# A change to a kernel

A Trainium2 kernel in Tile. Each change is traced through the code before it is run; then its result is given, and at the end why.

## The inputs

From the reference program:

~~~python
D_MODEL = 1024
BATCH = 1
SEQ = 256
DEPTH = 2
CHUNK = 64
PLE_DIM = 256
N_BRANCH = 4
LN_EPS = 1e-5
DEEPNORM_ALPHA = (2 * DEPTH) ** 0.25
DEEPNORM_BETA = (8 * DEPTH) ** -0.25
SB_HEADS = 4
SB_HEAD_DIM = 64
SB_BLOCK = 128
SB_W = SB_HEADS * SB_HEAD_DIM
SG_GROUPS = 4
SG_GROUP_DIM = 64
SG_CHUNK = 128
SG_W = SG_GROUPS * SG_GROUP_DIM
CA_HEADS = 4
CA_HEAD_DIM = 64
CA_LEFT_CHUNKS = 8
CA_BAND = (CA_LEFT_CHUNKS + 1) * CHUNK
CA_REL_MAX = 256
CA_REL_SIZE = (CHUNK - 1) + CA_REL_MAX + 1
CA_W = CA_HEADS * CA_HEAD_DIM
SSD_HEADS = 8
SSD_HEAD_DIM = 64
SSD_GROUPS = 2
SSD_HPG = SSD_HEADS // SSD_GROUPS
SSD_STATE = 64
SSD_CONV = 4
SSD_CHUNK = CHUNK
SSD_INNER = SSD_HEADS * SSD_HEAD_DIM
SSD_CONV_DIM = SSD_INNER + 2 * SSD_GROUPS * SSD_STATE
D_FF = 2816
N_EXPERTS = 8
TOP_K = 2
D_FF_EXPERT = 3584
N_DENSE = (DEPTH + 1) // 2
N_MOE = DEPTH // 2
COLS_A = 3 * SB_W
COLS_B = 2 * SG_W
COLS_C = 3 * CA_W
COLS_D = SSD_INNER + SSD_CONV_DIM + SSD_HEADS
~~~

The reference program's inputs, by name, type and shape:

~~~text
x: float32 [1, 256, 1024]
p: float32 [2, 1, 256, 256]
w_in: float32 [2, 1024, 7432]
w_br_a: float32 [2, 256, 1024]
w_br_b: float32 [2, 256, 1024]
w_br_c: float32 [2, 256, 1024]
w_br_d: float32 [2, 512, 1024]
w_out: float32 [2, 1024, 1024]
sg_ln_g: float32 [2, 256]
sg_ln_b: float32 [2, 256]
sg_w: float32 [2, 4, 128, 128]
sg_b: float32 [2, 4, 128]
ca_rel_bias: float32 [2, 4, 320]
ssd_conv_w: float32 [2, 4, 768]
ssd_conv_b: float32 [2, 768]
ssd_dt_bias: float32 [2, 8]
ssd_a_log: float32 [2, 8]
ssd_d: float32 [2, 8]
ssd_norm_g: float32 [2, 512]
ln1_g: float32 [2, 1024]
ln1_b: float32 [2, 1024]
ffn_w_gate: float32 [1, 1024, 2816]
ffn_w_up: float32 [1, 1024, 2816]
ffn_w_down: float32 [1, 2816, 1024]
moe_router: float32 [1, 1024, 8]
moe_w_gate: float32 [1, 8, 1024, 3584]
moe_w_up: float32 [1, 8, 1024, 3584]
moe_w_down: float32 [1, 8, 3584, 1024]
ple_w_gate: float32 [2, 1024, 1024]
ple_w_proj: float32 [2, 256, 1024]
ln2_g: float32 [2, 1024]
ln2_b: float32 [2, 1024]
~~~

## The kernel

This version passes the check below. Parts that the changes do not touch are left out, as marked.

~~~python
import math
from contextlib import ExitStack
import concourse.bass as bass
import concourse.tile as tile
from concourse import mybir
from concourse._compat import with_exitstack
from concourse.masks import make_identity
F32 = mybir.dt.float32
F32R = mybir.dt.float32r
I32 = mybir.dt.int32
AF = mybir.ActivationFunctionType
ALU = mybir.AluOpType
AX = mybir.AxisListType
PSUM = bass.MemoryType.PSUM
P = 128
D = 1024
KD = D // P
DEPTH = 2
SEQ = 256
TT = SEQ // P
HD = 64
FF = 2816
NE = 8
FE = 3584
FC = 512
NCH = FE // FC
ALPHA = (2 * DEPTH) ** 0.25
EPS = 1e-5
GC = math.sqrt(2.0 / math.pi)
GA = 0.044715
NEG = -1e30
BIG = 3e38
SET_ACT = "silu_and_others"
SET_EXP = "natural_log_exp_and_others"
C_CW, C_CB, C_DS, C_NG, C_DB, C_AL, NPRM = 0, 24, 30, 34, 38, 46, 54
UN = 1024
UW = 1056
RAW, MRAW, RING = 6, 8, 5
SK = 4
TAIL = 7
class Pair:
    def __init__(self, hi, lo):
        self.hi, self.lo = hi, lo
    def __getitem__(self, idx):
        return Pair(self.hi[idx], self.lo[idx])
    def view(self, pattern, **kw):
        return Pair(self.hi.rearrange(pattern, **kw), self.lo.rearrange(pattern, **kw))
class ActTables:
    def __init__(self, tc):
        self.tc, self.nc = tc, tc.nc
        self.pre, self.cur = None, []
    def _after(self, inst, name):
        self.tc.add_manual_dep(
            inst,
            name,
            mybir.DependencyInfo(mybir.DependencyClass.NoSync, mybir.DependencyReason.DATA),
            reason="activation table order",
        )
    def use(self, set_name):
        pre = self.nc.scalar.preload_act_table_set(set_name).ins
        for i in self.cur:
            self._after(pre, i.name)
        if self.pre is not None:
            self._after(pre, self.pre.name)
        self.pre, self.cur = pre, []
    def __call__(self, out, in_, func, **kw):
        i = self.nc.scalar.activation(out, in_, func, **kw).ins
        self._after(i, self.pre.name)
        self.cur.append(i)
@with_exitstack
def trunk_kernel(ctx: ExitStack, tc: tile.TileContext, a: dict, out: bass.AP, layers=DEPTH, tap=None):
    nc = tc.nc
    act = ActTables(tc)
    mm = nc.tensor.matmul
    const = ctx.enter_context(tc.tile_pool(name="const", bufs=1))
    ring = ctx.enter_context(tc.tile_pool(name="ring", bufs=1))
    base = ctx.enter_context(tc.tile_pool(name="base", bufs=2))
    psum = ctx.enter_context(tc.tile_pool(name="psum", bufs=4, space=PSUM))
    def pst(name):
        return psum.tile([P, 512], F32, tag="stream", name=name)
    def psa(name):
        return psum.tile([P, 512], F32, tag="acc", name=name)
    def split(src, hi, lo):
        nc.scalar.copy(hi, src)
        nc.vector.tensor_tensor(lo, src, hi.bitcast(F32), op=ALU.subtract)
    spare = []
    count = [0]
    def load(src, n=UN, keep=None):
        count[0] += 1
        if spare and count[0] % (RAW + MRAW) >= RAW:
            raw = spare[0].tile([P, UN], F32, tag="mraw", name="mraw", bufs=MRAW)
        else:
            raw = ring.tile([P, UW], F32, tag="raw", name="raw", bufs=RAW)
        nc.sync.dma_start(raw[:, :n], src)
        if keep is None:
            hi = ring.tile([P, UW], F32R, tag="hi", name="hi", bufs=RING)
            lo = ring.tile([P, UW], F32R, tag="lo", name="lo", bufs=RING)
        else:
            hi = keep.tile([P, UN], F32R, tag="khi", name="khi", bufs=SK)
            lo = keep.tile([P, UN], F32R, tag="klo", name="klo", bufs=SK)
        split(raw[:, :n], hi[:, :n], lo[:, :n])
        return Pair(hi[:, :n], lo[:, :n])
    def wmm(o, w, x, first, last):
        mm(o, w.hi, x.hi, start=first, stop=False, skip_group_check=True)
        mm(o, w.hi, x.lo, start=False, stop=False, skip_group_check=True)
        mm(o, w.lo, x.hi, start=False, stop=last, skip_group_check=True)
    def tmm(o, x, w, first, last):
        mm(o, x.hi, w.hi, start=first, stop=False, skip_group_check=True)
        mm(o, x.hi, w.lo, start=False, stop=False, skip_group_check=True)
        mm(o, x.lo, w.hi, start=False, stop=last, skip_group_check=True)
    def m1(o, l, r, first=True, last=True):
        mm(o, l, r, start=first, stop=last, skip_group_check=True)
    xT = Pair(
        base.tile([P, KD, SEQ], F32R, tag="xhi", name="xhi"),
        base.tile([P, KD, SEQ], F32R, tag="xlo", name="xlo"),
    )
    def load_xT(k0, n):
        raw = ring.tile([P, UW], F32, tag="raw", name="raw", bufs=RAW)
        nc.sync.dma_start(raw[:, : n * SEQ], a["xT"][:, k0 : k0 + n, :])
        r = raw[:, : n * SEQ].rearrange("p (k t) -> p k t", k=n)
        split(r, xT.hi[:, k0 : k0 + n, :], xT.lo[:, k0 : k0 + n, :])
    load_xT(0, 2)
    ident = const.tile([P, P], F32, name="ident")
    make_identity(nc, ident)
    tri = const.tile([P, 3, P], F32, name="tri")
    nc.gpsimd.memset(tri, 1.0)
    lim = const.tile([P, 3, P], F32, name="lim")
    nc.gpsimd.memset(lim, BIG)
    tris = const.tile([P, P], F32, name="tris")
    nc.gpsimd.memset(tris, 1.0)
    negtri = const.tile([P, P], F32, name="negtri")
    nc.gpsimd.memset(negtri, -1.0)
    negone = const.tile([P, P], F32, name="negone")
    nc.gpsimd.memset(negone, -1.0)
    one = const.tile([P, P], F32, name="one")
    nc.gpsimd.memset(one, 1.0)
    mean = const.tile([P, P], F32, name="mean")
    nc.gpsimd.memset(mean, 1.0 / 256.0)
    epst = const.tile([P, 1], F32, name="epst")
    nc.gpsimd.memset(epst, EPS)
    half = const.tile([P, 1], F32, name="half")
    nc.gpsimd.memset(half, -0.5)
    def sel(t, base_, cm, step, fill):
        nc.gpsimd.affine_select(
            t, t, pattern=[[step, P]], base=base_, channel_multiplier=cm, compare_op=ALU.is_ge, fill=fill
        )
    for j in (0, 2):
        sel(tri[:, j, :], 0, -1, 1, 0.0)
        sel(lim[:, j, :], -1, -1, 1, NEG)
    sel(tris, -1, -1, 1, 0.0)
    sel(negtri, 0, 1, -1, 0.0)
    lower = const.tile([P, NE, NE], F32, name="lower")
    nc.gpsimd.memset(lower, 1.0)
    nc.gpsimd.affine_select(
        lower, lower, pattern=[[1, NE], [-1, NE]], base=-1, channel_multiplier=0, compare_op=ALU.is_ge, fill=0.0
    )
    iota = const.tile([P, P], F32, name="iota")
    nc.gpsimd.iota(iota, pattern=[[1, P]], base=0, channel_multiplier=0, allow_small_or_imprecise_dtypes=True)
    tri0 = tri[:, 0, :]
    tri3 = tri.rearrange("p a b -> p (a b)")
    lim3 = lim.rearrange("p a b -> p (a b)")
    act.use(SET_ACT)
    x = const.tile([P, TT, D], F32, name="x")
    prm = const.tile([P, DEPTH, NPRM], F32, name="prm")
    def rsqrt_small(v, n, eps, pool):
        ve = pool.tile([P, n], F32, tag="rs0", name="rs0")
        r = pool.tile([P, n], F32, tag="rs1", name="rs1")
        q = pool.tile([P, n], F32, tag="rs2", name="rs2")
        g = nc.gpsimd
        g.tensor_scalar(ve, v, eps, None, op0=ALU.add)
        g.tensor_tensor(r, ve, half.to_broadcast([P, n]) if n > 1 else half, op=ALU.pow)
        g.tensor_tensor(q, r, r, op=ALU.mult)
        g.tensor_tensor(q, q, ve, op=ALU.mult)
        g.tensor_scalar(q, q, -0.5, 1.5, op0=ALU.mult, op1=ALU.add)
        g.tensor_tensor(r, r, q, op=ALU.mult)
        return r
    def layer_norm(res, dst, g, b, pool):
        st = pool.tile([P, 2, 6], F32, tag="lnst", name="lnst")
        for h in range(2):
            nc.vector.bn_stats(st[:, h, :], res[:, h * 512 : (h + 1) * 512])
        mv = pool.tile([P, 2], F32, tag="lnmv", name="lnmv")
        nc.vector.bn_aggr(mv, st)
        r = rsqrt_small(mv[:, 1:2], 1, EPS, pool)
        for h in range(2):
            s = slice(h * 512, (h + 1) * 512)
            nc.vector.scalar_tensor_tensor(
                dst[:, s], res[:, s], mv[:, 0:1], g[:, s], op0=ALU.subtract, op1=ALU.mult
            )
            nc.vector.scalar_tensor_tensor(dst[:, s], dst[:, s], r, b[:, s], op0=ALU.mult, op1=ALU.add)
    def transpose_split(src, t, dst):
        for h in range(2):
            ps = psa("xtp")
            for j in range(4):
                k = h * 4 + j
                nc.tensor.transpose(ps[:, j * P : (j + 1) * P], src[:, k * P : (k + 1) * P], ident)
            split(
                ps.rearrange("p (k t) -> p k t", k=4),
                dst.hi[:, h * 4 : h * 4 + 4, t * P : (t + 1) * P],
                dst.lo[:, h * 4 : h * 4 + 4, t * P : (t + 1) * P],
            )
    class Mixers:
        def __init__(self, l, wk, mix):
            self.l, self.wk, self.mix = l, wk, mix
            t = lambda shape, name: wk.tile(shape, F32, name=name, tag=name)
# ... lines 205 to 214 left out
            self.y = Pair(
                mix.tile([P, 10, SEQ], F32R, name="yhi", tag="yhi"),
                mix.tile([P, 10, SEQ], F32R, name="ylo", tag="ylo"),
            )
        def col(self, c):
            return self.prm[:, c : c + 1]
        def feat(self, unit, o, xT):
            w = load(a["w_feat"][self.l, unit]).view("p (k c) -> p k c", k=KD)
            for k in range(KD):
                wmm(o, w[:, k, :], xT[:, k, :], k == 0, k == KD - 1)
        def tok(self, items, hook=None):
            xT = self.xT
            ws = []
            for t in range(TT):
                for n, (src, cols, outs) in enumerate(items):
                    if t == 0:
                        ws.append([])
                    for u in range(2):
                        if t == 0:
                            ws[n].append(load(src[u], 4 * cols).view("p (k c) -> p k c", k=4))
                            if hook:
                                hook()
# ... lines 237 to 240 left out
        def project_tok(self, xT, hook):
# ... lines 242 to 251 left out
            for t in range(TT):
                nc.scalar.copy(self.vc[:, t, :], vc[t][:, :256])
                nc.vector.tensor_tensor(
                    self.dt[:, t, :], vc[t][:, 256:264], self.prm[:, C_DB : C_DB + 8], op=ALU.add
                )
            self.gelu2(vb, self.v.rearrange("p a b -> p (a b)"))
            self.tok([(a["w_va"][l], 256, [(va[:, 0:256], True), (va[:, 256:512], False)])])
            nc.scalar.copy(self.va.rearrange("p a b -> p (a b)"), va)
        def project_feat(self):
            l, xT = self.l, self.xT
            for i in range(6):
                ps = pst("pxbc")
                self.feat(i, ps[:, :SEQ], xT)
                self.conv(i, ps)
            for i in range(4):
                ps = pst("pz")
                self.feat(6 + i, ps[:, :SEQ], xT)
                act(self.sz[:, i, :], ps[:, :SEQ], AF.Silu)
            ps = pst("pu")
            for i in range(2):
                self.feat(10 + i, ps[:, i * SEQ : (i + 1) * SEQ], xT)
            self.gelu2(ps, self.u.rearrange("p a b -> p (a b)"))
        def pair_out(self, unit, dst, scale):
            ps = pst("pqk")
            for i in range(2):
                self.feat(unit + i, ps[:, i * SEQ : (i + 1) * SEQ], self.xT)
            nc.vector.tensor_scalar(dst.rearrange("p a b -> p (a b)"), ps, scale, None, op0=ALU.mult)
        def conv(self, i, ps):
            c = self.wk.tile([P, SEQ], F32, tag="cv", name="cv", bufs=2)
            nc.scalar.activation(
                c, ps[:, :SEQ], AF.Identity, bias=self.col(C_CB + i), scale=self.col(C_CW + 18 + i)
            )
            for j in range(3):
                s = 3 - j
                nc.vector.scalar_tensor_tensor(
                    c[:, s:], ps[:, : SEQ - s], self.col(C_CW + 6 * j + i), c[:, s:], op0=ALU.mult, op1=ALU.add
                )
            act(self.xbc[:, i, :], c, AF.Silu)
        def gelu2(self, ps, dst):
            s = self.wk.tile([P, 512], F32, tag="w512", name="w512", bufs=2)
            nc.scalar.activation(s, ps, AF.Square, scale=math.sqrt(GA))
            nc.vector.scalar_tensor_tensor(s, s, 1.0, ps, op0=ALU.add, op1=ALU.mult)
            act(s, s, AF.Tanh, scale=GC)
            nc.vector.scalar_tensor_tensor(dst, s, 1.0, ps, op0=ALU.add, op1=ALU.mult)
        def ssd_dt(self):
            wk = self.wk
            n = TT * 8
            dt = self.dt.rearrange("p a b -> p (a b)")
            w = lambda name: wk.tile([P, n], F32, tag=name, name=name)
            ab, e, s2, q = w("dta"), w("dte"), w("dts"), w("dtq")
            nc.vector.scalar_tensor_tensor(ab, dt, -1.0, dt, op0=ALU.mult, op1=ALU.max)
            act(e, ab, AF.Exp, scale=-1.0)
            nc.vector.tensor_scalar(ab, e, 2.0, None, op0=ALU.add)
            nc.vector.reciprocal(ab, ab)
            nc.vector.tensor_tensor(e, e, ab, op=ALU.mult)
            nc.vector.tensor_tensor(s2, e, e, op=ALU.mult)
            nc.vector.tensor_scalar(q, s2, 1.0 / 15.0, None, op0=ALU.mult)
            for m in (13, 11, 9, 7, 5, 3):
                nc.vector.scalar_tensor_tensor(q, q, 1.0 / m, s2, op0=ALU.add, op1=ALU.mult)
            nc.vector.scalar_tensor_tensor(q, q, 1.0, e, op0=ALU.add, op1=ALU.mult)
            nc.vector.tensor_scalar(dt, dt, 0.0, None, op0=ALU.max)
            nc.vector.scalar_tensor_tensor(dt, q, 2.0, dt, op0=ALU.mult, op1=ALU.add)
            ea = wk.tile([P, 8], F32, tag="ea", name="ea")
            act(ea, self.prm[:, C_AL : C_AL + 8], AF.Exp)
            self.da = wk.tile([P, TT, 8], F32, tag="da", name="da")
            for t in range(TT):
                nc.vector.scalar_tensor_tensor(
                    self.da[:, t, :], self.dt[:, t, :], -1.0, ea, op0=ALU.mult, op1=ALU.mult
                )
            ps = psa("pacs")
            m1(ps[:, 0:16], tri0, self.da.rearrange("p a b -> p (a b)"))
            m1(ps[:, 16:24], one, self.da[:, 0, :])
            self.acs = wk.tile([P, 24], F32, tag="acs", name="acs")
            nc.vector.tensor_copy(self.acs, ps[:, :24])
            self.off = wk.tile([P, 8], F32, tag="off", name="off")
            nc.vector.tensor_tensor(self.off, self.acs[:, 16:24], self.acs[:, 0:8], op=ALU.subtract)
            self.xdt = wk.tile([P, TT, 512], F32, tag="xdt", name="xdt")
            for t in range(TT):
                ps = psa("pxs")
                for i in range(4):
                    nc.tensor.transpose(
                        ps[:, i * P : (i + 1) * P], self.xbc[:, i, t * P : (t + 1) * P], ident
                    )
                nc.vector.tensor_tensor(
                    self.xdt[:, t, :].rearrange("p (h d) -> p h d", d=HD),
                    ps.rearrange("p (h d) -> p h d", d=HD),
                    self.dt[:, t, :].unsqueeze(2).to_broadcast([P, 8, HD]),
                    op=ALU.mult,
                )
            self.st = [wk.tile([P, 384], F32, tag="sp", name="st", bufs=2) for g in range(2)]
            for g in range(2):
                b = 64 * g
                bt, ct = self.xbc[b : b + 64, 4, :], self.xbc[b : b + 64, 5, :]
                ps = psa("pst")
                m1(ps[:, 0:256], bt[:, 0:P], ct, True, True)
                m1(ps[:, 256:384], bt[:, P:SEQ], ct[:, P:SEQ], False, True)
                nc.vector.tensor_tensor(self.st[g], ps[:, :384], tri3, op=ALU.mult)
        def ssd_pair(self, i):
            wk = self.wk
            ab = psa("pabc")
            for j in range(2):
                for t in range(TT):
                    h = 2 * i + j
                    m1(
                        ab[:, (2 * j + t) * P : (2 * j + t + 1) * P],
                        self.da[:, t, h : h + 1].to_broadcast([P, P]),
                        tri0,
                        j + t == 0,
                    )
            yp = psa("pyd")
            for j in range(2):
                h = 2 * i + j
                e = wk.tile([P, 384], F32, tag="e", name="e", bufs=2)
                for c, src, sc, op in (
                    (0, 2 * j, self.acs[:, h : h + 1], ALU.subtract),
                    (1, 2 * j + 1, self.off[:, h : h + 1], ALU.add),
                    (2, 2 * j + 1, self.acs[:, 8 + h : 9 + h], ALU.subtract),
                ):
                    nc.vector.tensor_scalar(
                        e[:, c * P : (c + 1) * P], ab[:, src * P : (src + 1) * P], sc, 0.0, op0=op, op1=ALU.min
                    )
                act(e, e, AF.Exp)
                nc.vector.tensor_tensor(e, e, self.st[h // 4], op=ALU.mult)
                b = 64 * j
                xd = self.xdt[:, :, h * HD : (h + 1) * HD]
                m1(yp[b : b + 64, 0:256], xd[:, 0, :], e[:, 0:256], True, False)
                m1(yp[b : b + 64, P:SEQ], xd[:, 1, :], e[:, 256:384], False, True)
            y = self.yd[:, i, :]
            nc.vector.scalar_tensor_tensor(
                y, self.xbc[:, i, :], self.col(C_DS + i), yp[:, :SEQ], op0=ALU.mult, op1=ALU.add
            )
            nc.vector.tensor_tensor(y, y, self.sz[:, i, :], op=ALU.mult)
        def ssd(self):
            wk = self.wk
            self.ssd_dt()
            self.yd = self.xbc[:, 0:4, :]
            ms = psa("pms")
            for i in range(4):
                self.ssd_pair(i)
                if i % 2 == 0:
                    sq = wk.tile([P, 2, SEQ], F32, tag="w512", name="sq", bufs=2)
                nc.scalar.activation(sq[:, i % 2, :], self.yd[:, i, :], AF.Square)
                if i % 2:
                    nc.vector.tensor_tensor(sq[:, 0, :], sq[:, 0, :], sq[:, 1, :], op=ALU.add)
                    m1(ms[:, (i // 2) * SEQ : (i // 2 + 1) * SEQ], mean, sq[:, 0, :], i == 1, True)
            r = wk.tile([P, 512], F32, tag="w512", name="w512", bufs=2)
            w = wk.tile([P, 512], F32, tag="w512", name="w512", bufs=2)
            act(w, ms, AF.Ln, bias=epst)
            act(r, w, AF.Exp, scale=-0.5)
            nc.vector.tensor_tensor(w, r, r, op=ALU.mult)
            nc.vector.scalar_tensor_tensor(w, ms, EPS, w, op0=ALU.add, op1=ALU.mult)
# ... lines 403 to 405 left out
                g = i // 2
                y = self.yd[:, i, :]
                nc.vector.scalar_tensor_tensor(
                    y, y, self.col(C_NG + i), r[:, g * SEQ : (g + 1) * SEQ], op0=ALU.mult, op1=ALU.mult
                )
            split(self.yd, self.y.hi[:, 6:10, :], self.y.lo[:, 6:10, :])
        def stick(self):
            wk = self.wk
            for i in range(2):
                yp = psa("pya")
                for j in range(2):
                    h, b = 2 * i + j, 64 * j
                    q, k = self.qa[b : b + 64, i, :], self.ka[b : b + 64, i, :]
                    z = psa("pza")
                    m1(z[:, 0:256], k[:, 0:P], q, True, False)
                    m1(z[:, 256:384], k[:, P:SEQ], q[:, P:SEQ], False, False)
                    z3 = z[:, :384]
                    sp = wk.tile([P, 3, P], F32, tag="sp", name="sp", bufs=2)
                    s = sp.rearrange("p a b -> p (a b)")
                    nc.scalar.activation(s, z3, AF.Abs)
                    act(s, s, AF.Exp, scale=-1.0)
                    act(s, s, AF.Ln, bias=1.0)
                    nc.vector.scalar_tensor_tensor(s, z3, 0.0, s, op0=ALU.max, op1=ALU.add)
                    nc.vector.tensor_tensor(
                        sp[:, 0:3:2, :], sp[:, 0:3:2, :], tris.unsqueeze(1).to_broadcast([P, 2, P]), op=ALU.mult
                    )
                    m1(z[:, 0:256], negtri, s[:, 0:256], False, False)
                    m1(z[:, P:SEQ], negone, s[:, 256:384], False, False)
                    m1(z[:, 256:384], negtri, s[:, 256:384], False, True)
                    e = wk.tile([P, 384], F32, tag="e", name="e", bufs=2)
                    nc.vector.tensor_tensor(e, z3, lim3, op=ALU.min)
                    act(e, e, AF.Exp)
                    v = self.va[:, :, h * HD : (h + 1) * HD]
                    m1(yp[b : b + 64, 0:256], v[:, 0, :], e[:, 0:256], True, False)
                    m1(yp[b : b + 64, P:SEQ], v[:, 1, :], e[:, 256:384], False, True)
                split(yp[:, :SEQ], self.y.hi[:, i, :], self.y.lo[:, i, :])
        def gating(self):
            wk = self.wk
            l = self.l
            nc.sync.dma_start(self.sgln, a["sgln"][l])
            nc.sync.dma_start(self.sgw, a["sgw"][l])
            sgb = wk.tile([P, 2, P], F32, tag="sgb", name="sgb")
            nc.sync.dma_start(sgb, a["sgb"][l])
            nc.vector.tensor_tensor(
                self.sgw, self.sgw, tri0.unsqueeze(1).to_broadcast([P, 4, P]), op=ALU.mult
            )
            mv = wk.tile([P, TT, 2], F32, tag="sgmv", name="sgmv")
            for t in range(TT):
                st = wk.tile([P, 6], F32, tag="sgst", name="sgst")
                nc.vector.bn_stats(st, self.v[:, t, :])
                nc.vector.bn_aggr(mv[:, t, :], st)
            r = rsqrt_small(mv[:, :, 1], TT, 4.0 * EPS, wk)
            for t in range(TT):
                v = self.v[:, t, :]
                nc.vector.scalar_tensor_tensor(
                    v, v, mv[:, t, 0:1], self.sgln[:, 0, :], op0=ALU.subtract, op1=ALU.mult
                )
                nc.vector.scalar_tensor_tensor(
                    v, v, r[:, t : t + 1], self.sgln[:, 1, :], op0=ALU.mult, op1=ALU.add
                )
            for i in range(2):
                ps = psa("pyb")
                for j in range(2):
                    g, b = 2 * i + j, 64 * j
                    for t in range(TT):
                        o = ps[b : b + 64, t * P : (t + 1) * P]
                        m1(o, self.v[:, t, g * 64 : (g + 1) * 64], self.sgw[:, g, :], t == 0, True)
                u = self.u[:, i, :]
                mx = wk.tile([P, SEQ], F32, tag="cv", name="mxd", bufs=2)
                nc.vector.tensor_tensor(
                    mx.rearrange("p (t s) -> p t s", t=TT),
                    ps[:, :SEQ].rearrange("p (t s) -> p t s", t=TT),
                    sgb[:, i, :].unsqueeze(1).to_broadcast([P, TT, P]),
                    op=ALU.add,
                )
                nc.vector.scalar_tensor_tensor(u, u, 0.5, mx, op0=ALU.mult, op1=ALU.mult)
                split(u, self.y.hi[:, 2 + i, :], self.y.lo[:, 2 + i, :])
        def band(self):
            wk = self.wk
            self.rel = wk.tile([P, 4, 256], F32, tag="xdt", name="rel")
            nc.sync.dma_start(self.rel, a["rel"][self.l])
            nc.vector.memset(self.rel[0:64, :, 192:256], NEG)
            for i in range(2):
                yp = psa("pyc")
                for j in range(2):
                    h, b = 2 * i + j, 64 * j
                    q, k = self.qc[b : b + 64, i, :], self.kc[b : b + 64, i, :]
                    ps = psa("psc")
                    m1(ps[:, 0:P], q[:, 0:P], k[:, 0:P], True, True)
                    m1(ps[:, P:384], q[:, P:SEQ], k, False, True)
                    s = wk.tile([P, 384], F32, tag="sp", name="sc", bufs=2)
                    m = wk.tile([P, 6], F32, tag="scm", name="scm", bufs=2)
                    for t, (lo, hi) in enumerate(((0, P), (P, 384))):
# ... lines 499 to 503 left out
                        )
                        act(
                            s[:, lo:hi], s[:, lo:hi], AF.Exp, bias=m[:, t : t + 1], accum_out=m[:, 2 + t : 3 + t]
                        )
                        nc.vector.reciprocal(m[:, 4 + t : 5 + t], m[:, 2 + t : 3 + t])
                        nc.vector.tensor_scalar(
                            s[:, lo:hi], s[:, lo:hi], m[:, 4 + t : 5 + t], None, op0=ALU.mult
                        )
                    tp = psa("ptp")
                    for c in range(3):
                        nc.tensor.transpose(tp[:, c * P : (c + 1) * P], s[:, c * P : (c + 1) * P], ident)
                    pt = wk.tile([P, 384], F32, tag="e", name="e", bufs=2)
                    nc.scalar.copy(pt, tp[:, :384])
                    v = self.vc[:, :, h * HD : (h + 1) * HD]
                    m1(yp[b : b + 64, 0:256], v[:, 0, :], pt[:, 0:256], True, False)
                    m1(yp[b : b + 64, P:SEQ], v[:, 1, :], pt[:, 256:384], False, True)
                split(yp[:, :SEQ], self.y.hi[:, 4 + i, :], self.y.lo[:, 4 + i, :])
    def gates(mx, f, xT, mix):
        t = mix.tile([P, 4, SEQ], F32, tag="t", name="t", bufs=5)
        for c in range(2):
            ps = pst("pg")
            for b in range(2):
                mx.feat(20 + 4 * f + 2 * c + b, ps[:, b * SEQ : (b + 1) * SEQ], xT)
            d = t[:, 2 * c : 2 * c + 2, :].rearrange("p a b -> p (a b)")
            if f < 4:
                nc.vector.tensor_copy(d, ps)
                act(d, d, AF.Tanh, scale=0.5)
            else:
                act(d, ps, AF.Tanh, scale=0.5)
        return t
    class Stream:
        def __init__(self, src):
            self.src, self.u, self.w = src, -1, None
        def get(self, i):
            if i // 8 != self.u:
                self.u = i // 8
                self.w = load(self.src[self.u])
            return self.w[:, (i % 8) * P : (i % 8 + 1) * P]
    def branches(mx, br, f, t, mg, mix):
        ps = [pst("pbr0"), pst("pbr1")]
        j = 0
        for b, n in enumerate((2, 2, 2, 4)):
            o = ps[b // 2][:, (b % 2) * SEQ : (b % 2 + 1) * SEQ]
# ... lines 547 to 562 left out
    def wide(acc, xs, w, t, first, last):
        for h in range(2):
            tmm(acc[t][h], xs, w[:, h * 512 : (h + 1) * 512], first, last)
    def accs(name, alloc=psa):
        return [[alloc(f"{name}{t}{h}") for h in range(2)] for t in range(TT)]
    def dense_ffn(l, x, xT, fp):
# ... lines 569 to 571 left out
        def down(f):
            wd[f] = load(a["ffn_down"][f], keep=fp if f >= nf - SK else None)
            if f < nf - TAIL:
                for t in range(TT):
                    wide(dacc, hs[f][:, t * P : (t + 1) * P], wd[f], t, f == 0, False)
        for f in range(nf):
# ... lines 578 to 584 left out
            g = fp.tile([P, SEQ], F32, tag="g", name="g", bufs=2)
            act(g, ps[0], AF.Silu)
            nc.vector.tensor_tensor(g, g, ps[1], op=ALU.mult)
            hs[f] = Pair(
                fp.tile([P, SEQ], F32R, tag="hhi", name="hhi", bufs=TAIL + 1),
                fp.tile([P, SEQ], F32R, tag="hlo", name="hlo", bufs=TAIL + 1),
# ... lines 591 to 601 left out
    class Route:
        def __init__(self, l, xT, fp):
            t = lambda name, shape=(P, TT, NE): fp.tile(list(shape), F32, name=name, tag=name)
            wr = Pair(fp.tile([P, KD, NE], F32R, name="wrhi"), fp.tile([P, KD, NE], F32R, name="wrlo"))
# ... lines 606 to 611 left out
            lT = fp.tile([NE, SEQ], F32, name="lT", tag="oh", bufs=2)
            nc.vector.tensor_copy(lT, ps[:NE, :SEQ])
            ps = psa("plg")
            for i in range(TT):
                nc.tensor.transpose(ps[:, i * NE : (i + 1) * NE], lT[:, i * P : (i + 1) * P], ident[:NE, :NE])
            lg = t("lg")
            nc.vector.tensor_copy(lg, ps[:, : TT * NE].rearrange("p (t e) -> p t e", t=TT))
            c = t("rc")
            four = (P, TT, NE, NE)
            gt, eq = t("gt", four), t("eq", four)
            lj = lg.unsqueeze(2).to_broadcast(list(four))
            le = lg.unsqueeze(3).to_broadcast(list(four))
            nc.vector.tensor_tensor(eq, lj, le, op=ALU.is_equal)
            nc.vector.tensor_tensor(gt, lj, le, op=ALU.is_gt)
            nc.vector.tensor_tensor(eq, eq, lower.unsqueeze(1).to_broadcast(list(four)), op=ALU.mult)
            nc.vector.tensor_tensor(gt, gt, eq, op=ALU.add)
            nc.vector.tensor_reduce(c, gt, axis=AX.X, op=ALU.add)
            self.sel, self.gate, self.rank = t("rsel"), t("rgate"), t("rrank")
            nc.vector.tensor_scalar(self.sel, c, 1.5, None, op0=ALU.is_lt)
            ps = psa("prk")
            m1(ps[:, 0:NE], tris, self.sel[:, 0, :], True, True)
            m1(ps[:, NE : 2 * NE], one, self.sel[:, 0, :], False, False)
            m1(ps[:, NE : 2 * NE], tris, self.sel[:, 1, :], False, True)
            m1(ps[:, 2 * NE : 3 * NE], one, self.sel[:, 0, :], False, False)
            m1(ps[:, 2 * NE : 3 * NE], one, self.sel[:, 1, :], False, True)
            nc.vector.tensor_copy(self.rank, ps[:, : 2 * NE].rearrange("p (t e) -> p t e", t=TT))
            self.lg, self.tot, self.fp = lg, ps, fp
        def gates(self):
            lg, fp = self.lg, self.fp
            most = fp.tile([P, 1], F32, name="most")
            nc.vector.tensor_reduce(most, self.tot[:, 2 * NE : 3 * NE], axis=AX.X, op=ALU.max)
            self.cnt = fp.tile([P, 1], I32, name="cnt")
            nc.vector.tensor_copy(self.cnt, most)
            m = fp.tile([P, TT], F32, name="rm")
            wide_m = m.unsqueeze(2).to_broadcast([P, TT, NE])
            nc.vector.tensor_reduce(m, lg, axis=AX.X, op=ALU.max)
            nc.vector.tensor_tensor(lg, lg, wide_m, op=ALU.subtract)
            act.use(SET_EXP)
            act(lg, lg, AF.Exp)
            act.use(SET_ACT)
            nc.vector.tensor_tensor(lg, lg, self.sel, op=ALU.mult)
            nc.vector.tensor_reduce(m, lg, axis=AX.X, op=ALU.add)
            nc.vector.reciprocal(m, m)
            nc.vector.tensor_tensor(self.gate, lg, wide_m, op=ALU.mult)
    def onehot(dst, rank, sel_):
        nc.vector.tensor_scalar(dst, iota, rank, sel_, op0=ALU.is_equal, op1=ALU.mult)
    def gather(oh, xt, n, dst):
        per = 512 // n
        for part, o in ((xt.hi, dst.hi), (xt.lo, dst.lo)):
            for k0 in range(0, KD, per):
                ps = psa("pga")
                for j in range(per):
                    k = k0 + j
                    for t in range(TT):
                        m1(
                            ps[:, j * n : (j + 1) * n],
                            part[:, t, k * P : (k + 1) * P],
# ... lines 669 to 674 left out
                if part is xt.hi:
                    nc.scalar.copy(d, p3)
                else:
                    nc.vector.tensor_copy(d, p3)
    class Expert:
        def __init__(self, wg, wu, wd, xg, fp):
            self.w, self.wd, self.xg, self.fp = (wg, wu), wd, xg, fp
            self.ps, self.h, self.hT = {}, None, None
            self.acc = None
        def proj(self, c, which):
            ps = pst("pe" + "gu"[which])
# ... lines 686 to 691 left out
            if which == 1:
                h = self.fp.tile([P, FC], F32, tag="g", name="eh", bufs=2)
                act(h, self.ps[0, c], AF.Silu)
                nc.vector.tensor_tensor(h, h, ps, op=ALU.mult)
                self.h = h
        def turn(self, c):
            h, ps = self.h, psa("pht")
            for j in range(FC // P):
                nc.tensor.transpose(ps[:, j * P : (j + 1) * P], h[:, j * P : (j + 1) * P], ident)
            self.hT = Pair(
                self.fp.tile([P, FC], F32R, tag="ethi", name="ethi", bufs=2),
                self.fp.tile([P, FC], F32R, tag="etlo", name="etlo", bufs=2),
            )
            split(ps, self.hT.hi, self.hT.lo)
# ... lines 706 to 719 left out
        def combine(self, oh, gate, x):
            y = Pair(
                self.fp.tile([P, D], F32R, tag="pp", name="eyhi", bufs=2),
                self.fp.tile([P, D], F32R, tag="pp", name="eylo", bufs=2),
            )
            ps = psa("poht")
            for t in range(TT):
                nc.tensor.transpose(ps[:, t * P : (t + 1) * P], oh[:, t, :].bitcast(F32), ident)
            ohT = self.fp.tile([P, SEQ], F32R, tag="ohT", name="ohT", bufs=2)
            nc.scalar.copy(ohT, ps[:, :SEQ])
            for h in range(2):
                s = slice(h * 512, (h + 1) * 512)
                split(self.acc[h], y.hi[:, s], y.lo[:, s])
            for t in range(TT):
                for h in range(2):
                    s = slice(h * 512, (h + 1) * 512)
                    ps = psa("pcb")
                    o = ohT[:, t * P : (t + 1) * P]
                    m1(ps, o, y.hi[:, s], True, False)
                    m1(ps, o, y.lo[:, s], False, True)
                    nc.vector.scalar_tensor_tensor(
                        x[:, t, s], ps, gate[:, t : t + 1], x[:, t, s], op0=ALU.mult, op1=ALU.add
                    )
    def moe(l, x, xt, fp, route, between):
        ohs, xgs = {}, {}
        def prepare(q):
            ohs[q] = fp.tile([P, TT, 2, P], F32R, tag="oh", name="oh", bufs=2)
            for t in range(TT):
                for j in range(2):
                    e = 2 * q + j
                    onehot(ohs[q][:, t, j, :], route.rank[:, t, e : e + 1], route.sel[:, t, e : e + 1])
            xgs[q] = Pair(
                base.tile([P, KD, SEQ], F32R, tag="xhi", name="xghi"),
                base.tile([P, KD, SEQ], F32R, tag="xlo", name="xglo"),
            )
            gather(ohs[q].rearrange("p t j s -> p t (j s)"), xt, 2 * P, xgs[q])
        def make(e):
            q, j = divmod(e, 2)
            return Expert(
                a["moe_gate"][e],
                a["moe_up"][e],
                a["moe_down"][e],
                xgs[q][:, :, j * P : (j + 1) * P],
                fp,
            )
# ... lines 765 to 770 left out
        for n, (e, c) in enumerate(steps):
            if c == NCH - 3 and e % 2 == 1 and e + 1 < NE:
                prepare(e // 2 + 1)
            if (e, c) == (0, 4):
                between()
            nxt = steps[n + 1] if n + 1 < len(steps) else None
            if nxt and nxt[1] == 0:
                ex[nxt[0]] = make(nxt[0])
# ... lines 779 to 786 left out
    def moe_rest(l, x, xt, fp, route):
        nc.vector.tensor_scalar(route.rank, route.rank, -float(P), None, op0=ALU.add)
        with tc.For_i(0, NE, 1) as e:
            oh = fp.tile([P, TT, P], F32R, tag="oh", name="oh2", bufs=2)
            for t in range(TT):
                onehot(oh[:, t, :], route.rank[:, t, 0:1], route.sel[:, t, 0:1])
            xg = Pair(
                base.tile([P, KD, P], F32R, tag="xhi", name="xghi"),
                base.tile([P, KD, P], F32R, tag="xlo", name="xglo"),
# ... lines 796 to 805 left out
            for v in (route.rank, route.sel, route.gate):
                s = fp.tile([P, TT, NE - 1], F32, tag="sh", name="sh")
                nc.vector.tensor_copy(s, v[:, :, 1:NE])
                nc.vector.tensor_copy(v[:, :, 0 : NE - 1], s)
    for l in range(layers):
        mixctx = ExitStack()
        mix = mixctx.enter_context(tc.tile_pool(name=f"mix{l}", bufs=1))
        with tc.tile_pool(name=f"wk{l}", bufs=1) as wk:
            mx = Mixers(l, wk, mix)
            rest = [2, 4, 6] if l == 0 else []
            def hook():
                while rest:
                    load_xT(rest.pop(0), 2)
                    if not rest:
                        nc.sync.dma_start(prm, a["prm"])
            mx.project_tok(xT, hook)
            mx.project_feat()
            praw = ring.tile([P, UW], F32, tag="raw", name="praw", bufs=RAW)
            nc.sync.dma_start(praw[:, :512], a["pT"][l].rearrange("p k t -> p (k t)"))
            pT = Pair(
                base.tile([P, 512], F32R, tag="phi", name="phi", bufs=1),
                base.tile([P, 512], F32R, tag="plo", name="plo", bufs=1),
            )
            split(praw[:, :512], pT.hi, pT.lo)
            pT = pT.view("p (k t) -> p k t", k=2)
            act.use(SET_EXP)
            mx.ssd()
            mx.pair_out(12, mx.qa, 0.125)
# ... lines 834 to 838 left out
            mx.gating()
            act.use(SET_ACT)
            if l == 0:
                nc.sync.dma_start(x, a["x"].rearrange("(a p) d -> p a d", p=P))
                nc.vector.tensor_scalar(x, x, ALPHA, None, op0=ALU.mult)
            if tap:
                tap("y", l, mx.y)
            ts = [gates(mx, f, xT, mix) for f in range(4)]
            br = Stream(a["w_br"][l])
            mg = Pair(
                base.tile([P, KD, SEQ], F32R, tag="xhi", name="mhi"),
                base.tile([P, KD, SEQ], F32R, tag="xlo", name="mlo"),
# ... lines 851 to 853 left out
            def proj_out(k):
                wo[k] = load(a["w_out"][l, k])
                if k < KD - SK:
                    for t in range(TT):
                        wide(acc, mg[:, k, t * P : (t + 1) * P], wo[k], t, k == 0, False)
# ... lines 859 to 871 left out
        with tc.tile_pool(name=f"ff{l}", bufs=1) as fp:
# ... lines 873 to 877 left out
            pp = [
                fp.tile([P, TT, 512], F32, tag="pp", name="pp", bufs=2),
                fp.tile([P, TT, 512], F32, tag="pp1", name="pp1"),
            ]
            for t in range(TT):
                for h in range(2):
                    nc.scalar.activation(pp[h][:, t, :], pacc[t][h], AF.Identity, scale=0.5)
            def norm_rows(n):
                r = fp.tile([P, 2, D], F32, tag="lng", name="lng")
                nc.sync.dma_start(r, a["lnp"][l, n : n + 2].rearrange("n p d -> p n d"))
                return r
            lng = norm_rows(0)
            xT = Pair(
                base.tile([P, KD, SEQ], F32R, tag="xhi", name="xhi"),
                base.tile([P, KD, SEQ], F32R, tag="xlo", name="xlo"),
# ... lines 893 to 899 left out
            def gated(h, fresh, apart):
                us, os = [], [pst("pgt0"), pst("pgt1")]
                def unit(t, u):
                    for j in range(2):
                        k = 2 * u + j
                        tmm(os[t], xT[:, k, t * P : (t + 1) * P], us[u][:, j, :], k == 0, k == KD - 1)
# ... lines 906 to 913 left out
                for t in range(TT):
                    g = fp.tile([P, 512], F32, tag="g", name="pg", bufs=2)
                    act(g, os[t], AF.Tanh, scale=0.5)
                    p = pp[h][:, t, :]
                    xs = x[:, t, h * 512 : (h + 1) * 512]
# ... lines 919 to 925 left out
            if l % 2:
                route = Route(l, xT, fp)
                xt = Pair(
                    fp.tile([P, TT, D], F32R, name="xthi"), fp.tile([P, TT, D], F32R, name="xtlo")
# ... lines 930 to 935 left out
            else:
                nc.vector.tensor_scalar(x[:, :, 512:], x[:, :, 512:], ALPHA, None, op0=ALU.mult)
            if tap:
                tap("x1", l, x)
            if l % 2 == 0:
                dense_ffn(l, x, xT, fp)
            else:
                with tc.tile_pool(name="mraw", bufs=1) as mraw:
# ... lines 944 to 946 left out
            if l + 1 < layers:
                xT = Pair(
                    base.tile([P, KD, SEQ], F32R, tag="xhi", name="xhi"),
                    base.tile([P, KD, SEQ], F32R, tag="xlo", name="xlo"),
                )
            def finish():
                for t in range(TT):
                    if l + 1 == layers:
                        xo = fp.tile([P, D], F32, tag="pp", name="xo", bufs=2)
                        layer_norm(x[:, t, :], xo, lng[:, 0, :], lng[:, 1, :], fp)
                        nc.sync.dma_start(out[t * P : (t + 1) * P, :], xo)
                    else:
                        layer_norm(x[:, t, :], x[:, t, :], lng[:, 0, :], lng[:, 1, :], fp)
                        transpose_split(x[:, t, :], t, xT)
            finish()
            if l + 1 < layers:
                nc.vector.tensor_scalar(x, x, ALPHA, None, op0=ALU.mult)
            elif l % 2:
                cnt = nc.values_load(route.cnt[0:1, 0:1], min_val=0, max_val=SEQ)
# ... lines 966 to 968 left out
def lay_out(np, i):
    f = {k: np.asarray(v) for k, v in i.items()}
    c = np.ascontiguousarray
    L = DEPTH
# ... lines 973 to 977 left out
    def units(m, cols):
        t = m.reshape(*m.shape[:-2], KD, P, m.shape[-1])
        return np.stack(
            [t[..., s : s + P].swapaxes(-3, -2).reshape(*m.shape[:-2], P, KD * P) for s in cols], axis=-3
        )
# ... lines 983 to 990 left out
    def halves(m):
        n = m.shape[-1]
        return c(m.reshape(L, 2, 4, P, n).transpose(0, 1, 3, 2, 4).reshape(L, 2, P, 4 * n))
# ... lines 994 to 1012 left out
    def tiles(v):
        return v.reshape(L, -1, P).transpose(0, 2, 1)
    rows = lambda v: np.broadcast_to(v[:, None, :], (L, P, v.shape[-1]))
    a["prm"] = c(
        np.concatenate(
# ... lines 1018 to 1030 left out
    a["sgb"] = c(np.repeat(f["sg_b"], 64, axis=1).reshape(L, 2, P, P).transpose(0, 2, 1, 3))
    q = np.arange(P)[:, None]
    k = np.arange(P)[None, :]
    idx = np.concatenate([np.clip(P + q - k, -63, 256), np.clip(q - k, -63, 256)], axis=1) + 63
    a["rel"] = c(f["ca_rel_bias"][:, :, idx].transpose(0, 2, 1, 3))
    a["lnp"] = c(np.stack([rows(f[n]) for n in ("ln1_g", "ln1_b", "ln2_g", "ln2_b")], axis=1))
    return a
def kernel(**inputs):
# ... lines 1039 to 1043 left out
    aps = {
        n: nc.dram_tensor(f"in_{n}", v.shape, mybir.dt.from_np(v.dtype), kind="ExternalInput").ap()
        for n, v in arrays.items()
    }
    out = nc.dram_tensor("out_0_dram", (SEQ, D), F32, kind="ExternalOutput").ap()
# ... lines 1049 to 1053 left out
~~~

## The check

Each version is built for the chip and then run in the instruction-level simulator with its race detector on. The run must end, and the outputs must be finite and agree with the reference within bounds. A version can fail by a data race, a semaphore race, a deadlock, NaN or inf, wrong values, a read of memory that it has not written, or a refusal by the build. The simulator fills memory that was never written with NaN and refuses most reads of bytes that still belong to an earlier tile. Tile gives a tile its slot at its first write; tiles of one tag take their slots in the order in which the code first writes them, while other ready work may be reordered; a deadlock over slots is found when the kernel is built.

## Change 1, to the kernel above

~~~diff
--- before.py
+++ after.py
@@ -29,7 +29,6 @@
 GC = math.sqrt(2.0 / math.pi)
 GA = 0.044715
 NEG = -1e30
-BIG = 3e38
 SET_ACT = "silu_and_others"
 SET_EXP = "natural_log_exp_and_others"
 C_CW, C_CB, C_DS, C_NG, C_DB, C_AL, NPRM = 0, 24, 30, 34, 38, 46, 54
@@ -124,8 +123,8 @@
     make_identity(nc, ident)
     tri = const.tile([P, 3, P], F32, name="tri")
     nc.gpsimd.memset(tri, 1.0)
-    lim = const.tile([P, 3, P], F32, name="lim")
-    nc.gpsimd.memset(lim, BIG)
+    mask = const.tile([P, 3, P], F32R, name="mask")
+    nc.gpsimd.memset(mask.bitcast(F32), 0.0)
     tris = const.tile([P, P], F32, name="tris")
     nc.gpsimd.memset(tris, 1.0)
     negtri = const.tile([P, P], F32, name="negtri")
@@ -146,7 +145,7 @@
         )
     for j in (0, 2):
         sel(tri[:, j, :], 0, -1, 1, 0.0)
-        sel(lim[:, j, :], -1, -1, 1, NEG)
+        sel(mask[:, j, :], -1, -1, 1, NEG)
     sel(tris, -1, -1, 1, 0.0)
     sel(negtri, 0, 1, -1, 0.0)
     lower = const.tile([P, NE, NE], F32, name="lower")
@@ -158,7 +157,9 @@
     nc.gpsimd.iota(iota, pattern=[[1, P]], base=0, channel_multiplier=0, allow_small_or_imprecise_dtypes=True)
     tri0 = tri[:, 0, :]
     tri3 = tri.rearrange("p a b -> p (a b)")
-    lim3 = lim.rearrange("p a b -> p (a b)")
+    mask3 = mask.rearrange("p a b -> p (a b)")
+    identr = const.tile([P, P], F32R, name="identr")
+    nc.scalar.copy(identr, ident)
     act.use(SET_ACT)
     x = const.tile([P, TT, D], F32, name="x")
     prm = const.tile([P, DEPTH, NPRM], F32, name="prm")
@@ -275,7 +276,7 @@
             ps = pst("pqk")
             for i in range(2):
                 self.feat(unit + i, ps[:, i * SEQ : (i + 1) * SEQ], self.xT)
-            nc.vector.tensor_scalar(dst.rearrange("p a b -> p (a b)"), ps, scale, None, op0=ALU.mult)
+            nc.scalar.activation(dst.rearrange("p a b -> p (a b)"), ps, AF.Identity, scale=scale)
         def conv(self, i, ps):
             c = self.wk.tile([P, SEQ], F32, tag="cv", name="cv", bufs=2)
             nc.scalar.activation(
@@ -324,7 +325,7 @@
             self.acs = wk.tile([P, 24], F32, tag="acs", name="acs")
             nc.vector.tensor_copy(self.acs, ps[:, :24])
             self.off = wk.tile([P, 8], F32, tag="off", name="off")
-            nc.vector.tensor_tensor(self.off, self.acs[:, 16:24], self.acs[:, 0:8], op=ALU.subtract)
+            nc.vector.tensor_tensor(self.off, self.acs[:, 0:8], self.acs[:, 16:24], op=ALU.subtract)
             self.xdt = wk.tile([P, TT, 512], F32, tag="xdt", name="xdt")
             for t in range(TT):
                 ps = psa("pxs")
@@ -362,15 +363,15 @@
             for j in range(2):
                 h = 2 * i + j
                 e = wk.tile([P, 384], F32, tag="e", name="e", bufs=2)
-                for c, src, sc, op in (
-                    (0, 2 * j, self.acs[:, h : h + 1], ALU.subtract),
-                    (1, 2 * j + 1, self.off[:, h : h + 1], ALU.add),
-                    (2, 2 * j + 1, self.acs[:, 8 + h : 9 + h], ALU.subtract),
+                for c, src, bias in (
+                    (0, 2 * j, self.acs[:, h : h + 1]),
+                    (1, 2 * j + 1, self.off[:, h : h + 1]),
+                    (2, 2 * j + 1, self.acs[:, 8 + h : 9 + h]),
                 ):
-                    nc.vector.tensor_scalar(
-                        e[:, c * P : (c + 1) * P], ab[:, src * P : (src + 1) * P], sc, 0.0, op0=op, op1=ALU.min
+                    nc.scalar.activation(
+                        e[:, c * P : (c + 1) * P], ab[:, src * P : (src + 1) * P], AF.Relu, bias=bias, scale=-1.0
                     )
-                act(e, e, AF.Exp)
+                act(e, e, AF.Exp, scale=-1.0)
                 nc.vector.tensor_tensor(e, e, self.st[h // 4], op=ALU.mult)
                 b = 64 * j
                 xd = self.xdt[:, :, h * HD : (h + 1) * HD]
@@ -420,21 +421,17 @@
                     m1(z[:, 0:256], k[:, 0:P], q, True, False)
                     m1(z[:, 256:384], k[:, P:SEQ], q[:, P:SEQ], False, False)
                     z3 = z[:, :384]
-                    sp = wk.tile([P, 3, P], F32, tag="sp", name="sp", bufs=2)
-                    s = sp.rearrange("p a b -> p (a b)")
+                    m1(z3, identr, mask3, False, False)
+                    s = wk.tile([P, 384], F32, tag="sp", name="sp", bufs=2)
                     nc.scalar.activation(s, z3, AF.Abs)
                     act(s, s, AF.Exp, scale=-1.0)
                     act(s, s, AF.Ln, bias=1.0)
                     nc.vector.scalar_tensor_tensor(s, z3, 0.0, s, op0=ALU.max, op1=ALU.add)
-                    nc.vector.tensor_tensor(
-                        sp[:, 0:3:2, :], sp[:, 0:3:2, :], tris.unsqueeze(1).to_broadcast([P, 2, P]), op=ALU.mult
-                    )
                     m1(z[:, 0:256], negtri, s[:, 0:256], False, False)
                     m1(z[:, P:SEQ], negone, s[:, 256:384], False, False)
                     m1(z[:, 256:384], negtri, s[:, 256:384], False, True)
                     e = wk.tile([P, 384], F32, tag="e", name="e", bufs=2)
-                    nc.vector.tensor_tensor(e, z3, lim3, op=ALU.min)
-                    act(e, e, AF.Exp)
+                    act(e, z3, AF.Exp)
                     v = self.va[:, :, h * HD : (h + 1) * HD]
                     m1(yp[b : b + 64, 0:256], v[:, 0, :], e[:, 0:256], True, False)
                     m1(yp[b : b + 64, P:SEQ], v[:, 1, :], e[:, 256:384], False, True)
@@ -526,7 +523,7 @@
                 mx.feat(20 + 4 * f + 2 * c + b, ps[:, b * SEQ : (b + 1) * SEQ], xT)
             d = t[:, 2 * c : 2 * c + 2, :].rearrange("p a b -> p (a b)")
             if f < 4:
-                nc.vector.tensor_copy(d, ps)
+                nc.scalar.copy(d, ps)
                 act(d, d, AF.Tanh, scale=0.5)
             else:
                 act(d, ps, AF.Tanh, scale=0.5)
~~~

### Trace

1. The hunks in order.
 - `BIG` goes away.
 - `lim` (F32, [P,3,P]) becomes `mask` (F32R, same shape). It is memset to 0.0 through a bitcast, then `sel` runs on blocks 0 and 2 with fill `NEG`.
 - `lim3` becomes `mask3`. New const tile `identr` (F32R [P,P], 512 bytes a partition), written by `nc.scalar.copy(identr, ident)`.
 - `pair_out`: the scaling leaves VectorE for a ScalarE Identity out of the "stream" bank.
 - `ssd_dt`: `self.off` changes sign.
 - `ssd_pair`: three VectorE subtract/add-and-min ops become ScalarE Relu with scale -1.0 and a bias column; the Exp takes scale -1.0.
 - `stick`: one more matmul into bank `z`. The multiply by `tris` and the min with `lim3` go; Exp reads `z3` directly. Tag "sp" gets shape [P,384].
 - `gates`: PSUM copy goes from VectorE to ScalarE.

2. Who writes `mask` before its first read? The memset covers all 384 columns as zeros; `sel(mask[:, j, :], -1, -1, 1, NEG)` rewrites columns 0..127 and 256..383. Both are GpSimd on SBUF, which is legal. The bitcast is a view of the same tile, so Tile can see the overlap and order the select after the memset. Block 1 keeps zeros. Nothing is unwritten.

3. Which entries does it mask? The kept condition is -1 - p + j >= 0, so j > p; for j <= p the value is -1e30. `tris` uses the same arguments (-1, -1, 1) with fill 0.0. So the zeros that the removed multiply gave on `sp[:, 0:3:2, :]` and the floor that `lim3` gave on blocks 0 and 2 cover the same set: p=0 keeps j=1..127, p=64 keeps 65..127, p=127 keeps none. Block 1 was free in both versions. The mask geometry agrees.

4. Is the dtype pair right for `m1(z3, identr, mask3, False, False)`? Both operands are F32R, in SBUF, 128 by 128 stationary and 128 by 384 moving; the output is 384 fp32 columns, 1536 bytes of a 2 KiB bank. `identr` is written by ScalarE in F32R, as `split` writes `hi`. The weaker spot is `mask`: block 1 is produced only by an F32-typed memset through `mask.bitcast(F32)`, and blocks 0 and 2 by an F32R-typed `affine_select` on GpSimd. Could a build check on rounded F32R operands object? The bit pattern of 0.0 needs no rounding, and the Trainium skill does not say that such a producer is refused. This remains a residual risk of refusal rather than a finding.

5. The accumulation bits in bank `z`, per head. The first `m1(z[:, 0:256], ..., True, False)` clears the bits of the bank over all four quadrants and sets columns 0..255. The second, start False, finds 256..383 clear, overwrites and sets them. The new matmul then finds all 384 bits set and adds. PE's PSUM writes land in issue order according to the Trainium skill's PSUM page, so no add reaches a column before its base value. Unmasked columns receive a sum of zeros: 0 times -1e30 is a finite zero, so no NaN arises and z is unchanged. Masked ones become about -1e30; rounding in F32R cannot matter at that size.

6. What does softplus give at -1e30? Abs gives 1e30, Exp with scale -1.0 gives 0, Ln with bias 1.0 gives ln(1) = 0. Then `scalar_tensor_tensor(s, z3, 0.0, s, op0=ALU.max, op1=ALU.add)` gives max(-1e30, 0) + 0 = 0. That is the zero the removed `tris` product supplied. A tiny residue from the Ln table would be within the tolerance of softplus itself. The three `negtri`/`negone` matmuls then add finite sums; masked entries stay near -1e30.

7. `act(e, z3, AF.Exp)`: masked entries go to 0, as Exp of -1e30 did before. Unmasked entries were min(z, 3e38), i.e. z itself. ScalarE may read PSUM. The instruction waits on the last `m1(z[:, 256:384], negtri, ...)`, since Tile tracks the bank; the removed VectorE min carried that wait and the Exp now carries it. No PE write to this `z` follows before its release.

8. Slots. In tag "sp" (2 buffers), `st`, `sp` and `sc` still hold 384 fp32 = 1536 bytes, and first writes keep the code's order. In tag "e" the first writer is now the Exp; again the order of tiles is the same. No added tile joins a rotating tag, so no slot cycle follows. The space grows by 512 bytes of `identr`; `mask` replaces `lim` byte for byte.

9. The sign in `ssd_pair`. Old c=0: exp(min(ab - acs, 0)). New: Relu(-ab + acs), then exp(-that). Since -max(acs - ab, 0) = min(ab - acs, 0), they match. For c=1, old min(ab + acs16 - acs0, 0); new off = acs0 - acs16 gives Relu(off - ab), whose negative is min(ab - off, 0), the same. c=2 uses `acs[:, 8+h]` as before. The last head, h = 7, reads column 15 and `off` column 7, inside 24 and 8. `off` has no other printed reader.

10. Activation tables. Is Relu or Identity present while `SET_EXP` is active? These calls bypass `act`, so the scheduler may place the Identity of `pair_out` beside either preload. The ScalarE page of the Trainium skill puts cheap functions (relu, copy, identity, abs) in every set, so either placement gives the right function. `nc.scalar.copy(identr, ident)` before `act.use(SET_ACT)` is a plain Copy, of the same filler kind; its input comes from `make_identity`, written earlier.

11. `pair_out` writes all 512 columns of `dst` from a full bank: i=0 and i=1 fill 0..255 and 256..511. Identity with scale computes scale * ps, the old product. The second `feat` starts with start=True after the first group has finished, which clears bits but not data. `gates` copies the same bank and then Tanh works in place; one ScalarE dependency that Tile orders.

12. Leftovers. `lim`, `lim3` and `BIG` have no printed reader after the change; `tris` still serves `Route`. Parts of `band`, `gates` and `ssd` are left out, so nothing is inferred there.

13. Weighing. Algebra, mask geometry, PSUM bits and slots all close. The riskiest new access is the F32R read of `mask3`; the full memset plus two selects close its bytes, and finite zero products close NaN. A refusal over the F32-typed memset or the GpSimd F32R select is the remaining possibility. The forecast is a pass.

Verdict before the run: it passes the check (chance of passing: 76 in 100).

### Result

The version passed the check.

## Why change 1 passed

A near version produced NaN or inf:

~~~text
NonfiniteError: dt.float32@pabc_872_set+256:[[512, 128], [1, 128]]_acted has 610 nonfinite elements, 3.72314453125%
~~~

From that version to this one:

~~~diff
--- before.py
+++ after.py
@@ -323,8 +323,8 @@
             m1(ps[:, 0:16], tri0, self.da.rearrange("p a b -> p (a b)"))
             m1(ps[:, 16:24], one, self.da[:, 0, :])
-            self.nacs = wk.tile([P, 16], F32, tag="nacs", name="nacs")
-            nc.vector.tensor_scalar(self.nacs, ps[:, :16], -1.0, None, op0=ALU.mult)
+            self.acs = wk.tile([P, 24], F32, tag="acs", name="acs")
+            nc.vector.tensor_copy(self.acs, ps[:, :24])
             self.off = wk.tile([P, 8], F32, tag="off", name="off")
-            nc.vector.tensor_tensor(self.off, ps[:, 16:24], self.nacs[:, 0:8], op=ALU.add)
+            nc.vector.tensor_tensor(self.off, self.acs[:, 0:8], self.acs[:, 16:24], op=ALU.subtract)
             self.xdt = wk.tile([P, TT, 512], F32, tag="xdt", name="xdt")
             for t in range(TT):
@@ -365,10 +365,13 @@
                 e = wk.tile([P, 384], F32, tag="e", name="e", bufs=2)
                 for c, src, bias in (
-                    (0, 2 * j, self.nacs[:, h : h + 1]),
+                    (0, 2 * j, self.acs[:, h : h + 1]),
                     (1, 2 * j + 1, self.off[:, h : h + 1]),
-                    (2, 2 * j + 1, self.nacs[:, 8 + h : 9 + h]),
+                    (2, 2 * j + 1, self.acs[:, 8 + h : 9 + h]),
                 ):
-                    act(e[:, c * P : (c + 1) * P], ab[:, src * P : (src + 1) * P], AF.Exp, bias=bias)
-                nc.vector.scalar_tensor_tensor(e, e, 1.0, self.st[h // 4], op0=ALU.min, op1=ALU.mult)
+                    nc.scalar.activation(
+                        e[:, c * P : (c + 1) * P], ab[:, src * P : (src + 1) * P], AF.Relu, bias=bias, scale=-1.0
+                    )
+                act(e, e, AF.Exp, scale=-1.0)
+                nc.vector.tensor_tensor(e, e, self.st[h // 4], op=ALU.mult)
                 b = 64 * j
                 xd = self.xdt[:, :, h * HD : (h + 1) * HD]
~~~

`ssd_pair` is where the near version broke. `self.da` is `-1.0` times `self.dt` times `ea`, with both factors positive, so the running sums in `ab` fall along the columns. Below the diagonal, where the column index is smaller than the partition, `ab` minus `acs` is positive and can be large. `self.st`, multiplied by `tri3`, later zeroes those entries, but only after Exp.

The line `AF.Relu, bias=bias, scale=-1.0` forms max(acs − ab, 0), and `act(e, e, AF.Exp, scale=-1.0)` then gets an exponent of at most 0, so its result is at most about 1.

The near version ran `AF.Exp` directly on `ab` and clamped afterwards with `op0=ALU.min`. Its message names `pabc` at +256, 128 by 128: that is block `2 * j` with j = 1, the c = 0 case. 610 of 16384 elements is the reported 3.723 %. The rule comes from the message: a nonfinite activation result fails the check, even where a later min with 1.0 would have made it finite.

In `stick` the same order holds: `m1(z3, identr, mask3, False, False)` adds -1e30 before Exp.

The trace in hindsight. The forecast was right. Step 9 decided it: it showed that −max(acs − ab, 0) equals min(ab − acs, 0), so the clamp still precedes Exp. It did not say that overflow of Exp below the diagonal is what the clamp prevents. Step 13 named "the F32R read of `mask3`" as the riskiest access; the near run points to the clamp in `ssd_pair` instead. Two statements in the trace are inexact, and neither carries the forecast. Step 12 lists `gates` among the parts left out, but both functions of that name are printed whole. Step 8 says that the first writer in tag "e" is now the Exp, which is true in `stick` only: in `ssd_pair` the Relu writes `e` first, and in `band` `nc.scalar.copy(pt, tp[:, :384])` does.

The result settles the doubt of step 4: the build took the F32-typed memset and the F32R select. Step 5 left unexamined that the 64-row matmuls and the 128-row `identr` matmul now follow each other into one bank; that is not run on a chip. No step rested on left-out lines.

To carry over. When a clamp and an Exp are moved between engines, check that the clamp still comes before the Exp on every entry, including those a later mask zeroes, because this check refuses a nonfinite intermediate.
